# A change to a kernel

A Trainium2 kernel in raw Bass. Each change is traced through the code before it is run; then its result is given, and at the end why.

## The inputs

From the reference program:

~~~python
D_MODEL = 1024
BATCH = 1
SEQ = 256
DEPTH = 1
PLE_DIM = 256
HEAD_DIM = 64
FOX_HEADS = 8
RWKV_HEADS = 8
FOX_WIDTH = FOX_HEADS * HEAD_DIM
RWKV_WIDTH = RWKV_HEADS * HEAD_DIM
MIX_WIDTH = FOX_WIDTH + RWKV_WIDTH
Q_BLOCK = 128
DECAY_LORA = 64
ICLR_LORA = 64
GATE_LORA = 128
FOX_IN = 4 * FOX_WIDTH + FOX_HEADS
RWKV_IN = 3 * RWKV_WIDTH + DECAY_LORA + ICLR_LORA + GATE_LORA
IN_WIDTH = FOX_IN + RWKV_IN
FOX_SPLIT_IDX = (FOX_WIDTH, 2 * FOX_WIDTH, 3 * FOX_WIDTH, 4 * FOX_WIDTH)
RWKV_SPLIT_IDX = (RWKV_WIDTH, 2 * RWKV_WIDTH, 3 * RWKV_WIDTH,
                  3 * RWKV_WIDTH + DECAY_LORA, 3 * RWKV_WIDTH + DECAY_LORA + ICLR_LORA)
N_EXPERTS = 32
TOP_K = 4
EXPERT_FF = 1024
SWIGLU_LIMIT = 7.0
SWIGLU_ALPHA = 1.702
MOE_BLOCK = 256
NORM_EPS = 1e-6
GN_EPS = 64e-5
kernel_name = "fox_rwkv7_hybrid_moe_ple_block"
~~~

The reference program's inputs, by name, type and shape:

~~~text
x: float32 [1, 256, 1024]
p: float32 [1, 1, 256, 256]
mix_norm: float32 [1, 1024]
w_in: float32 [1, 1024, 3848]
fox_f_bias: float32 [1, 8]
fox_q_norm: float32 [1, 64]
fox_k_norm: float32 [1, 64]
rwkv_mu: float32 [1, 1792]
rwkv_w0: float32 [1, 512]
rwkv_w2: float32 [1, 64, 512]
rwkv_a0: float32 [1, 512]
rwkv_a2: float32 [1, 64, 512]
rwkv_g2: float32 [1, 128, 512]
rwkv_k_k: float32 [1, 512]
rwkv_k_a: float32 [1, 512]
rwkv_r_k: float32 [1, 8, 64]
rwkv_ln_w: float32 [1, 512]
rwkv_ln_b: float32 [1, 512]
w_out: float32 [1, 1024, 1024]
moe_norm: float32 [1, 1024]
w_router: float32 [1, 1024, 32]
b_router: float32 [1, 32]
w_gu: float32 [1, 32, 1024, 2048]
b_gu: float32 [1, 32, 2048]
w_down: float32 [1, 32, 1024, 1024]
b_down: float32 [1, 32, 1024]
ple_norm: float32 [1, 1024]
w_ple_gate: float32 [1, 1024, 1024]
w_ple_proj: float32 [1, 256, 1024]
final_norm: float32 [1024]
~~~

## The kernel

This version passes the check below. Parts that the changes do not touch are left out, as marked.

~~~python
from contextlib import ExitStack
import concourse.bass as bass
from concourse import mybir
F32 = mybir.dt.float32
F16 = mybir.dt.float16
I32 = mybir.dt.int32
ALU = mybir.AluOpType
ACT = mybir.ActivationFunctionType
AX = mybir.AxisListType
P = 128
D = 1024
SEQ = 256
TB = SEQ // P
KD = D // P
PLE = 256
HD = 64
NHEAD = 8
NJ = NHEAD * HD // P
CH = 64
NC = SEQ // CH
NE = 32
TOPK = 4
FF = 1024
KF = FF // P
LIMIT = 7.0
# ... lines 26 to 28 left out
DECAY = 0.6065306597126334
SLOTS = 64
NCH = SEQ // SLOTS
# ... lines 32 to 40 stand in the diff
ZP = [(RW0 + 3 * FOXW, 256), (RW0 + FOXW, PW), (RW0, PW), (RW0 + 2 * FOXW, PW),
      (0, PW), (FOXW, PW), (3 * FOXW, PW), (2 * FOXW, PW)]
Z_PIECE = [0] * 2 + [1] * 4 + [2] * 4 + [3] * 4 + [4] * 4 + [5] * 4 + [6] * 4
NZ = len(Z_PIECE)
N_SHIFT = 14
Z_DONE = [2, 6, 10, 14, 18, 22, 26, NZ + 3]
# ... lines 47 to 49 left out
        out[name] = (at, at + n)
        at += n
    return out, at
# ... lines 53 to 59 stand in the diff
LEVELS = range(1, 6)
_heads = iter([("sc", 0), ("sc", 1)]
              + [x for h in range(NHEAD) for x in [("pt", h), ("o", h)] + [("sc", h + 2)] * (h + 2 < NHEAD)])
def take(n):
    return [x for _, x in zip(range(n), _heads)]
# ... lines 65 to 74 left out
PE_STEPS = ([f"hT{k}" for k in range(KD)] + ["z0", "z1"] + [f"z{n}" for n in range(2, 7)] + ["uwua"]
# ... lines 76 to 109 left out
DVE_STEPS = (["init", "rstd0", "hn0", "rstd1", "hn1"] + [f"hT{k}" for k in range(0, KD, 2)]
             + [f"sh{n}" for n in range(6)] + ["ksq", "scan"] + [f"sh{n}" for n in range(6, 10)] + ["kmax", "kk", "bprod"]
             + [f"sh{n}" for n in range(10, 14)] + ["tildes"]
             + mixv + ["cent", "vsq", "mix"] + [f"xo{g}" for g in range(4)]
             + [f"h2T{k}" for k in range(0, KD, 2)] + ["rs2", "h2"]
             + ["lg", "sel", "gr", "rr", "rrT", "valid", "oh", "tabs"])
# ... lines 116 to 122 stand in the diff
            return ctx.enter_context(nc.sbuf_tensor(name, shape, dt))
        def sem(name):
            return ctx.enter_context(nc.semaphore(name))
        PS = ctx.enter_context(nc.psum_tensor("PS", [P, 8, 512], F32))
        PSF = PS[:, :, :].rearrange("p b n -> p (b n)")
        ring = sb("ring", [P, NSLOT, KD * PW])
        con = sb("con", [P, NCONST])
        prm = sb("prm", [P, NPARAM])
        xq = sb("xq", [P, TB * D])
        hT = sb("hT", [P, KD, SEQ])
        B = sb("B", [P, 15, D])
        FG = sb("FG", [P, NJ, SEQ])
        FV = sb("FV", [P, TB, FOXW])
        rz = sb("rz", [P, 4, SEQ + 4])
        LZ = sb("LZ", [P, 2, SEQ])
        lora = sb("lora", [P, 2 * FOXW])
        wff = sb("wff", [P, KD, NHEAD])
        wr = sb("wr", [P, KD, NE])
        brt = sb("brt", [P, NE])
        S = sb("S", [P, 2, NJ * HD])
        XU = sb("XU", [P, 2, NJ * HD])
        WC = sb("WC", [P, NJ * NC])
        col = sb("col", [P, 32])
        epsc = sb("epsc", [P, 4])
# ... lines 147 to 154 stand in the diff
            a = PARAM[name][0] + i
            return prm[:, a:a + 1]
        def b4(i):
# ... lines 158 to 160 left out
        def bank(b, w=512):
            return PS[:, b, 0:w]
# ... lines 163 to 167 left out
        QT = xq[:, 0:D].rearrange("p (j t) -> p j t", j=NJ)
        KT = xq[:, D:2 * D].rearrange("p (j t) -> p j t", j=NJ)
        hn = B[:, 0:2, :]
        AR = B[:, 10:12, :].rearrange("p a n -> p (a n)").rearrange("p (g s c) -> p g s c", g=16, s=2)
        rzf = rz[:, :, :].rearrange("p a b -> p (a b)")[:, 0:1024]
# ... lines 173 to 179 stand in the diff
        wgate = B[:, 2:10, :].rearrange("p (q a) n -> p q (a n)", q=2)
        wproj = B[:, 0:2, :]
        pTt = B[:, 14, 0:512].rearrange("p (k t) -> p k t", k=2)
        gfin = B[:, 10, :]
        ht2 = hT[:, :, :].rearrange("p a b -> p (a b)")
# ... lines 185 to 198 stand in the diff
        tmp8 = rzf[0:8, 0:768].rearrange("p (s t) -> p s t", s=3)
        R = fv2[:, 0:24 * NE].rearrange("p (s e) -> p s e", e=NE)
# ... lines 201 to 213 stand in the diff
        s_bt = sem("expert_bias_landed")
        s_tail = sem("tail_weights_landed")
        s_pe = sem("tensor_steps_done")
        s_dve = sem("vector_steps_done")
# ... lines 218 to 235 stand in the diff
        s_tdve = sem("tail_vector_steps_done")
        s_tact = sem("tail_scalar_steps_done")
        s_out = sem("output_stored")
        def value(names):
            return {n: i + 1 for i, n in enumerate(names)}
        pe_at = value(PE_STEPS)
        dve_at, act_at = value(DVE_STEPS), value(ACT_STEPS)
# ... lines 243 to 257 left out
        block = ctx.enter_context(nc.Block())
        @block.sync
        def _(sp):
            for b in range(TB):
                sp.dma_start(xs[:, b, :], t["x"][:, b * D:(b + 1) * D]).then_inc(s_x[b], 16)
            sp.dma_start(con[:, :], t["con"]).then_inc(s_in, 16)
            sp.dma_start(prm[:, :], t["prm"]).then_inc(s_in, 16)
            def piece(n, src, cols):
                sp.dma_start(ring[:, n % NSLOT, 0:KD * cols], src).then_inc(s_slot[n % NSLOT], 16)
            for n in range(NSLOT):
                piece(n, t[f"wz{n}"], ZP[n][1])
                if n == 0:
                    sp.dma_start(lora[:, :], t["lora"]).then_inc(s_aux, 16)
# ... lines 271 to 313 stand in the diff
                sp.wait_ge(s_tdve, tdve_at[f"out{g}"])
                sp.dma_start(out[:, b, cols], xs[:, b, cols]).then_inc(s_out, 16)
            sp.wait_ge(s_out, 16 * 4)
        @block.tensor
        def _(pe):
            def fin(mm, name):
                finish(mm, "pe", name)
            ident = c_("ident")
            blk = c_("blk")
# ... lines 323 to 329 left out
            pe.wait_ge(s_act, act_at[f"hT{KD - 1}"])
            pe.wait_ge(s_dve, dve_at[f"hT{KD - 2}"])
            def z(n, halves=(0, 1)):
                if n >= 4 and 0 in halves:
                    pe.wait_ge(s_act, act_at[f"z{n - 4}"])
                    if n == NZ - 1:
                        pe.wait_ge(s_act, act_at["qrs"])
                    elif n == NZ:
                        pe.wait_ge(s_act, act_at["krs"])
                piece = Z_PIECE[n] if n < NZ else 7
                first = n >= NZ or n == 0 or Z_PIECE[n - 1] != piece
                if first and n != NZ:
                    pe.wait_ge(s_slot[piece % NSLOT], 16 * (piece // NSLOT + 1))
# ... lines 343 to 365 left out
            pe.wait_ge(s_act, act_at["lz"])
            pe.wait_ge(s_aux, 64)
            for j in range(NJ):
                cols = slice((j % 2) * SEQ, (j % 2 + 1) * SEQ)
# ... lines 370 to 375 left out
            pe.wait_ge(s_act, act_at["swaa"])
# ... lines 377 to 393 left out
            for n in range(10, 18):
                if n == 16:
                    pe.wait_ge(s_dve, dve_at["sh13"])
                    pe.wait_ge(s_act, act_at["g"])
# ... lines 398 to 400 left out
            pe.wait_ge(s_act, act_at["nk"])
# ... lines 402 to 404 left out
            def matrices(kind):
# ... lines 406 to 408 left out
                elif kind == "kp":
                    pe.wait_ge(s_act, act_at["vp"])
                    fin(per_head(4, blocks(1), eye), "kp0")
                elif kind == "ma":
                    pe.wait_ge(s_act, act_at["kp"])
# ... lines 414 to 420 left out
                elif kind == "qss":
                    pe.wait_ge(s_dve, dve_at["qsq"])
                    pe.wait_ge(s_act, act_at[f"z{NZ - 2}"])
# ... lines 424 to 427 left out
            def level(kind, k):
# ... lines 429 to 431 left out
                elif kind == "t":
                    pe.wait_ge(s_act, act_at[f"q{k}"])
                    fin(per_head(6, blocks(14), blocks(4)), f"t{k}")
                else:
                    pe.wait_ge(s_act, act_at[f"q{k}"])
                    fin(per_head(4, blocks(4), blocks(14)), f"tt{k}")
            def head(kind, h):
                j, rows = h // 2, slice(64 * (h % 2), 64 * (h % 2) + 64)
                dec = slice(rows.start, rows.start + 40)
                if kind == "sc":
                    pe.wait_ge(s_dve, dve_at[f"ck{h}"])
                    if h == 0:
                        pe.wait_ge(s_act, act_at[f"z{NZ + 2}"])
# ... lines 445 to 453 left out
                else:
                    pe.wait_ge(s_act, act_at[f"pt{h}"])
# ... lines 456 to 462 left out
            def state(kind, c):
# ... lines 464 to 484 left out
                elif kind == "u":
                    pe.wait_ge(s_act, act_at[f"x{c}"])
# ... lines 487 to 490 left out
                else:
                    if c:
                        pe.wait_ge(s_act, act_at[f"y{c - 1}"])
# ... lines 494 to 515 left out
            pe.wait_ge(s_act, act_at[f"y{NC - 1}"])
            sums(4, b4(8), "mean")
            pe.wait_ge(s_dve, dve_at[f"o{NHEAD - 1}"])
            pe.wait_ge(s_slot[4], 32)
# ... lines 520 to 523 left out
            pe.wait_ge(s_slot[5], 32)
# ... lines 525 to 530 left out
            for k in range(KD):
                if k >= 4:
                    if k % 2:
                        pe.wait_ge(s_act, act_at[f"h2T{k - 4}"])
                    else:
                        pe.wait_ge(s_dve, dve_at[f"h2T{k - 4}"])
# ... lines 537 to 539 left out
            pe.wait_ge(s_act, act_at[f"h2T{KD - 1}"])
            pe.wait_ge(s_dve, dve_at[f"h2T{KD - 2}"])
# ... lines 542 to 556 left out
            for b in range(TB):
                mm = pe.transpose(PS[:, 3, b * P:(b + 1) * P], rows4(12 + 4 * b), ident)
            fin(mm, "grT")
            for b in range(TB):
                mm = pe.matmul(PS[:, 4, 0:1], SEL4[:, b, :], c_("ones")[:, 0:1], start=(b == 0), stop=(b == 1))
            fin(mm, "count")
            pe.wait_ge(s_dve, dve_at["valid"])
            fin(pe.matmul(PS[:, 5, 0:1], c_("tri"), col[:, 20:21], start=True, stop=True), "pos")
            pe.wait_ge(s_dve, dve_at["oh"])
            pe.wait_ge(s_act, act_at["grT"])
            for b in range(TB):
                mm = pe.matmul(PS[:, 6, b * 64:b * 64 + IW], RRT[:, b * P:(b + 1) * P], OH, start=True, stop=True)
            fin(mm, "ri")
# ... lines 570 to 576 stand in the diff
                    pe.matmul(bank(2 * q + b), GRT[0:NE, b * P:(b + 1) * P], bdn[:, q * 512:(q + 1) * 512],
                              start=True, stop=True)
            pe.wait_ge(s_bd, 16)
            start_sums(0)
            pe.wait_ge(s_dve, dve_at["tabs"])
# ... lines 582 to 591 stand in the diff
                    for q in range(2):
                        rows = slice(64 * q, 64 * q + 64)
                        mm = pe.matmul(bank(2 * q + b), GTs[rows, b * P:(b + 1) * P], ysb[rows, :],
                                       start=False, stop=False, skip_group_check=True)
                mm.then_inc(s_scat, 1)
            def project(g):
                b, q = g // 2, g % 2
                for k in range(2):
# ... lines 600 to 653 stand in the diff
            project(3)
            pe.wait_ge(s_ysb, last_item + 2)
            pe.wait_ge(s_gt, last_item + 2)
            scatter()
            project(1)
            for b in range(TB):
                pe.wait_ge(s_tdve, tdve_at[f"x3{b}"])
                for k in range(KD):
                    mm = pe.transpose(PS[:, b + 2 * (k // 4), k % 4 * P:(k % 4 + 1) * P],
                                      xs[:, b, k * P:(k + 1) * P], ident)
                finish(mm, "tpe", f"t{b}")
            finish(project(0), "tpe", "pp")
            for b in range(TB):
                pe.wait_ge(s_tact, tact_at[f"hT{b}"])
                pe.wait_ge(s_tdve, tdve_at[f"hT{b}"])
                for q in range(2):
                    w = wgate[:, q, :].rearrange("p (k c) -> p k c", k=KD)
                    for k in range(KD):
# ... lines 672 to 681 stand in the diff
            def link(ins):
                chain[0] += 1
                ins.then_inc(s_al, 1)
                act.wait_ge(s_al, chain[0])
            def fin(ins, name):
                finish(ins, "act", name)
            def pe_done(name):
                act.wait_ge(s_pe, pe_at[name])
            eps = epsc[:, 0:1]
            act.wait_ge(s_dve, dve_at["init"])
            for b in range(TB):
# ... lines 693 to 695 left out
                act.wait_ge(s_act, act_at[f"ssq{b}"])
# ... lines 697 to 701 left out
            def z(n):
# ... lines 703 to 713 left out
                elif n == NZ:
                    act.wait_ge(s_dve, dve_at["kn"])
                    fin(act.activation(tmp8[:, 0, :], PS[0:NHEAD, n % 4, 0:SEQ], ACT.Identity,
                                       bias=p_("fb")[0:NHEAD, :]), f"z{n}")
# ... lines 718 to 726 left out
            for j in range(NJ):
                cols = slice((j % 2) * SEQ, (j % 2 + 1) * SEQ)
# ... lines 729 to 750 left out
            for kind, n in MIX_ORDER:
                if kind == "z":
                    z(n)
                    if n == NZ:
                        act.wait_ge(s_dve, dve_at["ffabs"])
                        fin(act.activation(tmp8[:, 1, :], tmp8[:, 1, :], ACT.Exp, scale=-1.0), "ffe")
                        act.wait_ge(s_act, act_at["ffe"])
                        fin(act.activation(tmp8[:, 1, :], tmp8[:, 1, :], ACT.Ln, bias=1.0), "ffl")
                elif kind in ("bp", "kp"):
                    i, b0 = {"bp": (6, 6), "kp": (7, 4)}[kind]
# ... lines 761 to 777 left out
                elif kind == "pt":
# ... lines 779 to 781 left out
                    fin(act.activation(lzf, PS[:, 2, 0:3 * P], ACT.Copy), f"pt{n}")
                elif kind == "x":
                    pe_done(f"x{n}")
                    fin(act.activation(XU[:, 0, :], PS[:, 4, 0:256], ACT.Copy), f"x{n}")
                elif kind == "y":
                    pe_done(f"y{n}")
                    fin(act.activation(b4(8)[:, :, n * CH:(n + 1) * CH],
# ... lines 789 to 803 stand in the diff
            for b in range(TB):
                ins = act.activation(H2[:, b, :], xs[:, b, :], ACT.Square, accum_out=col[:, b:b + 1])
# ... lines 806 to 815 stand in the diff
            fin(ins, "lex")
            pe_done("grT")
# ... lines 818 to 845 stand in the diff
                src = xs[:, b, cols]
                w = src.shape[-1]
                fin_t(act.activation(ring[:, n // 4, (n % 4) * D:(n % 4) * D + w], src, ACT.Square,
                                     accum_out=col[:, n:n + 1]), name)
            for b in range(TB):
                act.wait_ge(s_tpe, tpe_at[f"t{b}"])
                for k in range(4, KD):
                    ins = act.activation(hT[:, k, b * P:(b + 1) * P], PS[:, 2 + b, (k - 4) * P:(k - 3) * P], ACT.Copy,
                                         scale=p_("ple", k))
                fin_t(ins, f"hT{b}")
                squares(b, b, slice(0, D), f"ssq{b}")
# ... lines 857 to 859 left out
            for g in range(4):
                b, q = g // 2, g % 2
                act.wait_ge(s_tpe, tpe_at[f"gate{g}"])
                fin_t(act.activation(H3[:, b, q * PW:(q + 1) * PW], bank(2 * q + b), ACT.Sigmoid,
                                     scale=col[:, 4 + b:5 + b]), f"gate{g}")
                act.wait_ge(s_tdve, tdve_at[f"x4{g}"])
                squares(6 + g, b, slice(q * PW, (q + 1) * PW), f"sq{g}")
                if q:
                    act.wait_ge(s_tdve, tdve_at[f"sum{b}"])
                    fin_t(act.activation(col[:, 12 + b:13 + b], col[:, 10 + b:11 + b], ACT.Sqrt, bias=eps,
                                         scale=1.0 / D), f"sd{b}")
        @block.vector
        def _(v):
            chain = [0]
            def link(ins):
                chain[0] += 1
                ins.then_inc(s_vl, 1)
                v.wait_ge(s_vl, chain[0])
            def fin(ins, name):
                finish(ins, "dve", name)
                v.wait_ge(s_dve, dve_at[name])
            def pe_done(name):
                v.wait_ge(s_pe, pe_at[name])
            def act_done(name):
                v.wait_ge(s_act, act_at[name])
            def tt(o, a, b, op):
                return v.tensor_tensor(o, a, b, op)
# ... lines 887 to 961 left out
            for kind, n in MIX_ORDER:
# ... lines 963 to 1037 left out
                elif kind == "d":
# ... lines 1039 to 1043 left out
                    w = WC[:, :].rearrange("p (j c) -> p j c", j=NJ)[:, :, n:n + 1].to_broadcast([P, NJ, HD])
                    fin(tt(nxt, nxt, w, ALU.mult), f"s{n}")
            pe_done("mean")
            fin(v.scalar_tensor_tensor(out=B[:, 8, :], in0=two(4), scalar=-1.0 / HD, in1=B[:, 8, :],
                                       op0=ALU.mult, op1=ALU.add), "cent")
            fin(tt(B[:, 1, :], B[:, 8, :], B[:, 8, :], ALU.mult), "vsq")
            act_done("gsd")
            link(tt(B[:, 8, :], B[:, 8, :], B[:, 1, :], ALU.mult))
            for j in range(NJ):
                ins = v.tensor_scalar(b4(8)[:, j, :], b4(8)[:, j, :], p_("ln_w", j), p_("ln_b", j), ALU.mult, ALU.add)
# ... lines 1054 to 1065 stand in the diff
                q, b = g // 2, g % 2
                dst = xs[:, b, q * 512:(q + 1) * 512]
                fin(tt(dst, bank(g), dst, ALU.add), f"xo{g}")
# ... lines 1069 to 1075 stand in the diff
            for b in range(TB):
                ins = v.scalar_tensor_tensor(out=H2[:, b, :], in0=xs[:, b, :], scalar=col[:, 4 + b:5 + b], in1=gmoe,
                                             op0=ALU.mult, op1=ALU.mult)
            fin(ins, "h2")
            pe_done("logits")
            v.wait_ge(s_aux, 64)
            for b in range(TB):
                ins = v.scalar_tensor_tensor(out=R[:, b, :], in0=PS[:, 0, b * NE:(b + 1) * NE],
                                             scalar=col[:, 4 + b:5 + b], in1=brt[:, :], op0=ALU.mult, op1=ALU.add)
# ... lines 1085 to 1120 left out
            link(v.scalar_tensor_tensor(out=RT, in0=PS[:, 1, 0:2 * NE].rearrange("p (b e) -> p b e", b=TB), scalar=FAR,
                                        in1=SEL, op0=ALU.add, op1=ALU.mult))
            for b in range(TB):
                ins = tt(R[:, 4 + 4 * b:8 + 4 * b, :], RT[:, b, :].unsqueeze(1).to_broadcast([P, NCH, NE]),
                         c_("far").rearrange("p (c e) -> p c e", c=NCH), ALU.add)
            fin(ins, "rr")
            pe_done("rrT")
            fin(v.tensor_copy(RRT, PS[:, 2, 0:SEQ]), "rrT")
            pe_done("count")
            fin(v.tensor_scalar(col[:, 20:21], PS[:, 4, 0:1], c_("thr"), None, ALU.is_gt), "valid")
# ... lines 1131 to 1142 stand in the diff
                return T[:, i, b:b + 1] if isinstance(i, int) else T[:, bass.ds(i, 1), b]
            def select(i):
# ... lines 1145 to 1203 stand in the diff
            def fin_t(ins, name):
                finish(ins, "tdve", name)
                v.wait_ge(s_tdve, tdve_at[name])
            v.wait_ge(s_scat, last_item + 2)
            for b in range(TB):
                for q in range(2):
                    dst = xs[:, b, q * PW:(q + 1) * PW]
                    ins = tt(dst, bank(2 * q + b), dst, ALU.add)
# ... lines 1212 to 1220 left out
            for g in range(4):
                b, q = g // 2, g % 2
                cols = slice(q * PW, (q + 1) * PW)
# ... lines 1224 to 1227 left out
                if q:
# ... lines 1229 to 1233 left out
                    for q2 in range(2):
                        cols = slice(q2 * PW, (q2 + 1) * PW)
# ... lines 1236 to 1266 left out
def kernel(**inputs):
# ... lines 1268 to 1274 left out
    def cols(w):
# ... lines 1276 to 1281 left out
    for name, w in [("mix", cols(a["mix_norm"][0])), ("moe", cols(a["moe_norm"][0])), ("ple", cols(a["ple_norm"][0])),
# ... lines 1283 to 1285 left out
                    ("ln_w", cols(a["rwkv_ln_w"][0])), ("ln_b", cols(a["rwkv_ln_b"][0])),
                    ("qn", np.tile(a["fox_q_norm"][0], 2)[:, None]), ("kn", np.tile(a["fox_k_norm"][0], 2)[:, None])]:
        prm[:, PARAM[name][0]:PARAM[name][1]] = w
    prm[0:NHEAD, PARAM["fb"][0]] = a["fox_f_bias"][0]
    w_in = a["w_in"][0]
    host = {"x": chunks(a["x"][0]), "con": constants(np), "prm": prm,
            "lora": np.concatenate([np.concatenate([a["rwkv_w2"][0], a["rwkv_a2"][0]], 0), a["rwkv_g2"][0]], 1),
            "wff": chunks(w_in[:, 4 * FOXW:4 * FOXW + NHEAD]), "wr": chunks(a["w_router"][0]),
            "brt": rep(a["b_router"]), "gmoe": rep(a["moe_norm"]), "gfin": rep(a["final_norm"]),
            "pT": chunks(a["p"][0, 0].T), "wproj": chunks(a["w_ple_proj"][0]),
            "wo": np.stack([chunks(a["w_out"][0][:, q * PW:(q + 1) * PW]) for q in range(2)]),
# ... lines 1297 to 1306 stand in the diff
    for name, w in host.items():
        w = np.ascontiguousarray(w)
        arrays[f"in_{name}"] = w
        t[name] = nc.dram_tensor(f"in_{name}", w.shape, mybir.dt.from_np(w.dtype), kind="ExternalInput").ap()
    out = nc.dram_tensor("out_0", (SEQ, D), F32, kind="ExternalOutput").ap()
    fox_rwkv7_moe_ple(nc, t, out.rearrange("(b p) d -> p b d", p=P))
    r = run(nc, [arrays], core_ids=[0])
    return r.results[0]["out_0"].reshape(1, SEQ, D)
~~~

## The check

Each version is built for the chip and then run in the instruction-level simulator with its race detector on. The run must end, and the outputs must be finite and agree with the reference within bounds. A version can fail by a data race, a semaphore race, a deadlock, NaN or inf, wrong values, a read of memory that it has not written, or a refusal by the build. The simulator fills memory that was never written with NaN and refuses most reads of bytes that still belong to an earlier tile.

## Change 1, to the kernel above

~~~diff
--- before.py
+++ after.py
@@ -32,9 +32,6 @@
 NITEM = NE + SEQ * TOPK // SLOTS
 IW = NITEM + 1
 NSLOT = 6
-NRAW = 3
-WSCALE = 64.0
-MARKS = 3
 PW = 512
 FAR = 1000.0
 FOXW, RW0 = NHEAD * HD, 4 * NHEAD * HD + NHEAD
@@ -53,7 +50,7 @@
 CONST, NCONST = layout([("ident", P), ("blk", P), ("inclT", CH), ("strictT", CH), ("m0", CH)]
                        + [(f"m{k}T", CH) for k in range(6)]
                        + [("eye", CH), ("causal", 3 * P), ("reset", SEQ), ("tri", P), ("ones", SEQ),
-                          ("iota_s", 2 * SLOTS), ("delta", NHEAD), ("iota_i", IW), ("thr", 1), ("eval", 1),
+                          ("iota_s", 2 * SLOTS), ("delta", NHEAD), ("iota_i", IW), ("thr", 1), ("eval", P),
                           ("far", P)])
 PARAM, NPARAM = layout([("mix", KD), ("moe", KD), ("ple", KD), ("mu", N_SHIFT), ("w0", NJ), ("a0", NJ), ("k_k", NJ),
                         ("k_a", NJ), ("r_k", NJ), ("ln_w", NJ), ("ln_b", NJ), ("qn", 1), ("kn", 1), ("fb", 1)])
@@ -116,7 +113,7 @@
 ACT_STEPS = (["ssq0", "sd0", "ssq1", "sd1"] + [f"hT{k}" for k in range(1, KD, 2)]
              + [f"z{n}" for n in range(6)] + ["lz", "z6", "swaa"] + [f"z{n}" for n in range(7, 10)] + ["nk", "exps", "g"]
              + [f"z{n}" for n in range(10, 18)] + ["vp"] + mixa
-             + ["gsd"] + [f"h2T{k}" for k in range(1, KD, 2)] + ["ssq2", "sd2", "hh", "lex", "grT"])
+             + ["gsd"] + [f"h2T{k}" for k in range(1, KD, 2)] + ["ssq2", "sd2", "lex", "grT"])
 def fox_rwkv7_moe_ple(nc, t, out):
     with ExitStack() as ctx:
         def sb(name, shape, dt=F32):
@@ -147,8 +144,7 @@
         EI = sb("EI", [1, 64], I32)
         RI = sb("RI", [P, IW, TB])
         GI = sb("GI", [P, IW, TB])
-        bcur = sb("bcur", [P, 16])
-        bT = FG[:, :, :].rearrange("p a b -> p (a b)")[:, 0:NE * 16].rearrange("p (e n) -> p e n", n=16)
+        bT = FG[:, :, :].rearrange("p a b -> p (a b)")[0:2 * NE, :]
         def c_(name):
             return con[:, CONST[name][0]:CONST[name][1]]
         def p_(name, i=0):
@@ -173,7 +169,7 @@
         att = rz[:, :, :].rearrange("p a b -> p (a b)")[:, 0:768].rearrange("p (s n) -> p s n", s=2)
         lzf = LZ[:, :, :].rearrange("p a b -> p (a b)")[:, 0:384]
         mixT = hT
-        H2 = B[:, 10:12, :]
+        H2 = B[:, 12:14, :]
         H3 = B[:, 12:14, :]
         h2T = B[:, 0:2, :].rearrange("p a n -> p (a n)").rearrange("p (k t) -> p k t", k=KD)
         gmoe = B[:, 14, :]
@@ -185,14 +181,11 @@
         bdn = ht2[0:NE, 0:D]
         e_g, e_s, e_l, e_act = (ht2[:, 512 * a:512 * a + 512] for a in range(4))
         fv2 = FV[:, :, :].rearrange("p a b -> p (a b)")
-        def half(ap):
-            return ap.bitcast(F16)
-        HH = half(B[:, 12, :]).rearrange("p (b d) -> p b d", b=TB)
-        HL = half(B[:, 13, :]).rearrange("p (b d) -> p b d", b=TB)
-        xh, xl, ah, al = (half(fv2[:, a:a + 256]) for a in (0, 256, 512, 768))
-        PM = half(rzf[:, 0:TB * SLOTS // 2]).rearrange("p (b t) -> p b t", b=TB)
+        xT, aT = fv2[:, 0:512], fv2[:, 512:1024]
+        PM = rzf[:, 0:TB * SLOTS].rearrange("p (b t) -> p b t", b=TB)
         PG = rzf[:, 128:128 + 2 * TB * SLOTS].rearrange("p (b t) -> p b t", b=TB)
         GTs = rzf[:, 512:768]
+        OHB = rzf[0:2 * NE, 768:768 + SLOTS]
         ysb = B[:, 11, 0:512]
         zpad = B[:, 11, 512:1024]
         CQ, CK, CKh = lora[:, 0:SEQ], lora[:, SEQ:2 * SEQ], lora[:, 2 * SEQ:3 * SEQ]
@@ -201,13 +194,13 @@
         RRT, GRT = lora[:, 0:SEQ], lora[:, SEQ:2 * SEQ]
         SEL4 = lora[:, 2 * SEQ:3 * SEQ].rearrange("p (b n) -> p b n", b=TB)
         OH = lora[:, 768:768 + IW]
+        EF = lora[:, 848:848 + IW]
         TOP = lora[:, 832:848].rearrange("p (b n) -> p b n", b=TB)
         GTEQ = LZ[:, 0, 0:192]
         s_x = [sem(f"x{b}_landed") for b in range(TB)]
         s_in = sem("constants_landed")
         s_aux = sem("small_weights_landed")
         s_slot = [sem(f"slot{i}_landed") for i in range(NSLOT)]
-        s_hl = sem("low_parts_of_x")
         s_bd = sem("b_down_landed")
         s_x2 = sem("x_again_landed")
         s_gm = sem("moe_gain_landed")
@@ -218,18 +211,19 @@
         s_act = sem("scalar_steps_done")
         s_vl = sem("vector_op_done")
         s_al = sem("scalar_op_done")
-        s_hi = sem("high_parts_split")
-        s_lo = sem("low_parts_split")
         s_used = sem("expert_pieces_used")
         s_sel = sem("selection_built")
+        s_ohb = sem("expert_one_hot_built")
         s_gath = sem("tokens_gathered")
-        s_xh = sem("gathered_high_parts")
-        s_xl = sem("gathered_low_parts")
+        s_xT = sem("gathered_tokens_in_sbuf")
         s_gtp = sem("gate_matrix_transposed")
         s_gt = sem("gate_matrix_in_sbuf")
         s_glu = sem("glu_clamped")
         s_sig = sem("glu_sigmoid_done")
         s_eact = sem("expert_activation_done")
+        s_atp = sem("activation_transposed")
+        s_atv = sem("first_half_of_transpose_in_sbuf")
+        s_ata = sem("second_half_of_transpose_in_sbuf")
         s_ysb = sem("expert_output_in_sbuf")
         s_scat = sem("expert_output_added")
         s_tpe = sem("tail_tensor_steps_done")
@@ -271,43 +265,52 @@
                     sp.dma_start(wff[:, :, :], t["wff"].rearrange("p (k n) -> p k n", k=KD)).then_inc(s_aux, 16)
                     sp.dma_start(wr[:, :, :], t["wr"].rearrange("p (k n) -> p k n", k=KD)).then_inc(s_aux, 16)
                     sp.dma_start(brt[:, :], t["brt"]).then_inc(s_aux, 16)
-            for n, slot, before in ((6, 0, 1), (7, 1, 5), (8, 4, 17), (9, 5, 21)):
-                sp.wait_ge(s_pe, pe_at[f"z{before}"])
-                src = t[f"wz{n}"] if n < len(ZP) else t["wo"][n - len(ZP)]
-                sp.dma_start(ring[:, slot, :], src).then_inc(s_slot[slot], 16)
-            for q, before in ((0, 25), (1, NZ + 2), (2, 9)):
-                sp.wait_ge(s_pe, pe_at[f"z{before}"])
+            def first_item(q):
                 sp.dma_start(ring[:, q, :], t["we"][0, q]).then_inc(s_slot[q], 16)
+            def after(n):
+                sp.wait_ge(s_pe, pe_at[f"z{n}"])
+            after(1)
+            piece(6, t["wz6"], PW)
+            after(5)
+            piece(7, t["wz7"], PW)
+            after(9)
+            first_item(2)
+            after(13)
+            first_item(3)
+            after(17)
+            sp.dma_start(ring[:, 4, :], t["wo"][0]).then_inc(s_slot[4], 16)
+            after(21)
+            sp.dma_start(ring[:, 5, :], t["wo"][1]).then_inc(s_slot[5], 16)
+            after(25)
+            first_item(0)
+            after(NZ + 2)
+            first_item(1)
             sp.wait_ge(s_pe, pe_at[f"sc{NHEAD - 1}"])
             sp.dma_start(xq[:, :], t["x"]).then_inc(s_x2, 16)
             sp.wait_ge(s_dve, dve_at[f"o{NHEAD - 1}"])
-            sp.dma_start(bT.rearrange("p e n -> p (e n)"), t["bT"]).then_inc(s_bt, 16)
+            sp.dma_start(bT, t["bT"]).then_inc(s_bt, 16)
             sp.wait_ge(s_pe, pe_at[f"y{NC - 1}"])
             sp.dma_start(gmoe, t["gmoe"]).then_inc(s_gm, 16)
             sp.wait_ge(s_dve, dve_at["mix"])
             for q in range(2):
                 sp.dma_start(wgate[:, q, :], t["wgate"][q]).then_inc(s_tail, 16)
-            def first_item(q):
-                sp.wait_ge(s_lo, q - 2)
-                sp.dma_start(ring[:, q - 3, :], t["we"][0, q]).then_inc(s_slot[q - 3], 16)
-            first_item(3)
+            sp.wait_ge(s_pe, pe_at["xo1"])
             first_item(4)
             sp.wait_ge(s_pe, pe_at["xo3"])
+            first_item(5)
             sp.dma_start(bdn, t["bdn"]).then_inc(s_bd, 16)
             sp.wait_ge(s_dve, dve_at["lg"])
-            sp.wait_ge(s_hl, 1)
             sp.dma_start(pTt.rearrange("p k t -> p (k t)"), t["pT"]).then_inc(s_tail, 16)
             sp.dma_start(gfin, t["gfin"]).then_inc(s_tail, 16)
             sp.dma_start(wproj.rearrange("p a n -> p (a n)"), t["wproj"]).then_inc(s_tail, 16)
-            first_item(5)
             sp.wait_ge(s_dve, dve_at["tabs"])
             last_item = sp.value_load(EI[0:1, NITEM + 1:NITEM + 2], min_val=NE - 1, max_val=NITEM - 1)
             with sp.Fori(0, last_item) as i:
                 e = sp.value_load(EI[0:1, bass.ds(i + 1, 1)], min_val=0, max_val=NE - 1)
                 for q in range(6):
-                    sp.wait_ge(s_lo, 6 * i + (q + 4))
-                    sp.dma_start(ring[:, q % NRAW, :], t["we"][bass.ds(e, 1), q, :, :].rearrange("a p n -> (a p) n"))\
-                        .then_inc(s_slot[q % NRAW], 16)
+                    sp.wait_ge(s_used, 6 * i + (q + 1))
+                    sp.dma_start(ring[:, q, :], t["we"][bass.ds(e, 1), q, :, :].rearrange("a p n -> (a p) n"))\
+                        .then_inc(s_slot[q], 16)
             for g in range(4):
                 b, q = g // 2, g % 2
                 cols = slice(q * PW, (q + 1) * PW)
@@ -570,7 +573,7 @@
             for b in range(TB):
                 mm = pe.matmul(PS[:, 7, b * 64:b * 64 + IW], GRT[:, b * P:(b + 1) * P], OH, start=True, stop=True)
             fin(mm, "gi")
-            pe.matmul(PS[0:1, 1, 0:IW], c_("eval"), OH, start=True, stop=True)
+            pe.matmul(PS[:, 1, 0:IW], c_("eval"), OH, start=True, stop=True)
             fin(pe.matmul(PS[0:1, 1, NITEM + 1:NITEM + 2], col[:, 20:21], c_("ones")[:, 0:1], start=True, stop=True), "ei")
             def start_sums(b):
                 for q in range(2):
@@ -582,10 +585,9 @@
             def gather(n):
                 pe.wait_ge(s_sel, n)
                 for k in range(KD):
-                    for a, src in enumerate((HH, HL)):
-                        for b in range(TB):
-                            mm = pe.matmul(PS[:, 6, k * SLOTS:(k + 1) * SLOTS], src[:, b, k * P:(k + 1) * P],
-                                           PM[:, b, :], start=(a + b == 0), stop=(a + b == 2))
+                    for b in range(TB):
+                        mm = pe.matmul(PS[:, 6, k * SLOTS:(k + 1) * SLOTS], H2[:, b, k * P:(k + 1) * P], PM[:, b, :],
+                                       start=(b == 0), stop=(b == TB - 1))
                 mm.then_inc(s_gath, 1)
             def scatter():
                 for b in range(TB):
@@ -600,54 +602,53 @@
                     mm = pe.matmul(bank(4 + g), pTt[:, k, b * P:(b + 1) * P], wproj[:, k, q * 512:(q + 1) * 512],
                                    start=(k == 0), stop=(k == 1))
                 return mm
-            def parts(q):
-                w = half(ring[:, NRAW + q % NRAW, :]).rearrange("p (s k c) -> p s k c", s=2, k=KD)
-                return w[:, 0], w[:, 1]
-            pe.wait_ge(s_hl, 1)
+            LANDED = (2, 2, 1, 1, 2, 2)
+            def product(i, q, bank_, lhs, first):
+                w = ring[:, q, :].rearrange("p (k h c) -> p k h c", k=4, h=2)
+                pe.wait_ge(s_slot[q], 16 * i + 16 * (LANDED[q] + 1))
+                for k in range(4):
+                    for h in range(2):
+                        mm = pe.matmul(PS[64 * h:64 * h + 64, bank_, :], lhs(4 * (q % 2) + k), w[:, k, h, :],
+                                       start=(first and k == 0), stop=(q % 2 == 1 and k == 3))
+                mm.then_inc(s_used, 1)
+            def x_of(k):
+                return xT[:, k * SLOTS:(k + 1) * SLOTS]
+            def act_of(k):
+                a = k % 4 * P + k // 4 * SLOTS
+                return aT[:, a:a + SLOTS]
             gather(1)
             start_sums(1)
-            for n in range(MARKS):
-                mm = pe.matmul(bank(4), half(zpad[:, 0:64]), half(zpad[:, 0:256]), start=True, stop=True)
-                mm.then_inc(s_used, 1)
+            pe.wait_ge(s_bt, 16)
             last_item = pe.value_load(EI[0:1, NITEM + 1:NITEM + 2], min_val=NE - 1, max_val=NITEM - 1)
             def item(i, last=False):
-                pe.wait_ge(s_xl, i + 1)
+                pe.wait_ge(s_ohb, i + 1)
+                pe.wait_ge(s_xT, i + 1)
+                for h in range(2):
+                    for s in range(2):
+                        pe.matmul(PS[64 * h:64 * h + 64, 6 + s, :], OHB[NE * s:NE * s + NE, :],
+                                  bT[NE * s:NE * s + NE, 512 * h:512 * h + 512], start=True, stop=False)
                 for q in range(4):
-                    wh, wl = parts(q)
-                    pe.wait_ge(s_lo, 6 * i + (q + 1))
-                    for f in range(4):
-                        n = (q % 2) * 4 + f
-                        o = PS[:, 6 + q // 2, n * SLOTS:(n + 1) * SLOTS]
-                        cols = slice(f * P, (f + 1) * P)
-                        for k in range(KD):
-                            slots = slice(k * SLOTS, (k + 1) * SLOTS)
-                            pe.matmul(o, wh[:, k, cols], xh[:, slots], start=(k == 0), stop=False)
-                            pe.matmul(o, wh[:, k, cols], xl[:, slots], start=False, stop=False)
-                            mm = pe.matmul(o, wl[:, k, cols], xh[:, slots], start=False, stop=(k == KD - 1))
-                    mm.then_inc(s_used, 1)
-                pe.wait_ge(s_glu, i + 1)
-                if not last:
-                    gather(i + 2)
+                    product(i, q, 6 + q // 2, x_of, False)
                 pe.wait_ge(s_ysb, i + 1)
                 pe.wait_ge(s_gt, i + 1)
                 scatter()
+                pe.wait_ge(s_glu, i + 1)
                 for b in range(TB):
                     mm = pe.transpose(PS[:, 5, b * P:(b + 1) * P], PG[:, b, :], ident)
                 mm.then_inc(s_gtp, 1)
+                pe.wait_ge(s_eact, i + 1)
+                for c in range(4):
+                    mm = pe.transpose(PS[:, 7, c * P:(c + 1) * P], e_act[:, c * P:(c + 1) * P], ident)
+                mm.then_inc(s_atp, 1)
                 if last:
                     pe.wait_ge(s_tail, 80)
                     project(2)
-                pe.wait_ge(s_eact, i + 1)
+                else:
+                    gather(i + 2)
+                pe.wait_ge(s_atv, i + 1)
+                pe.wait_ge(s_ata, i + 1)
                 for q in range(4, 6):
-                    wh, wl = parts(q)
-                    pe.wait_ge(s_lo, 6 * i + (q + 1))
-                    o = PS[64 * (q - 4):64 * (q - 4) + 64, 4, :]
-                    for k in range(KF):
-                        slots = slice(k * SLOTS, (k + 1) * SLOTS)
-                        pe.matmul(o, ah[:, slots], wh[:, k, :], start=(k == 0), stop=False)
-                        pe.matmul(o, ah[:, slots], wl[:, k, :], start=False, stop=False)
-                        mm = pe.matmul(o, al[:, slots], wh[:, k, :], start=False, stop=(k == KF - 1))
-                    mm.then_inc(s_used, 1)
+                    product(i, q, 4, act_of, q == 4)
             with pe.Fori(0, last_item) as i:
                 item(i)
             item(last_item, last=True)
@@ -672,10 +673,6 @@
                         mm = pe.matmul(bank(2 * q + b), hT[:, k, b * P:(b + 1) * P], w[:, k, :],
                                        start=(k == 0), stop=(k == KD - 1))
                     finish(mm, "tpe", f"gate{2 * b + q}")
-        @block.gpsimd
-        def _(pool):
-            pool.wait_ge(s_act, act_at["hh"])
-            pool.tensor_tensor(HL, H2, HH, ALU.subtract).then_inc(s_hl, 1)
         @block.scalar
         def _(act):
             chain = [0]
@@ -789,15 +786,6 @@
                                        PS[:, 6, 0:256].rearrange("p (j t) -> p j t", j=NJ), ACT.Copy), f"y{n}")
             pe_done("var")
             fin(rsqrt(B[:, 1, :], two(6), epsc[:, 1:2]), "gsd")
-            def high(i, q):
-                act.wait_ge(s_slot[q % NRAW], 32 * i + (16 * ((2, 2, 1)[q % NRAW] + q // NRAW + 1)))
-                if not isinstance(i, int):
-                    act.wait_ge(s_used, 6 * i + (q + MARKS - 2))
-                act.activation(half(ring[:, NRAW + q % NRAW, 0:2048]), ring[:, q % NRAW, :], ACT.Copy,
-                               scale=WSCALE).then_inc(s_hi, 1)
-            high(0, 0)
-            pe_done("xo1")
-            high(0, 1)
             for k in range(1, KD, 2):
                 pe_done(f"h2T{k}")
                 fin(act.activation(h2T[:, k, :], PS[:, 4 + k % 4, 0:SEQ], ACT.Copy, scale=p_("moe", k)), f"h2T{k}")
@@ -806,10 +794,6 @@
             fin(ins, "ssq2")
             act.wait_ge(s_act, act_at["ssq2"])
             fin(act.activation(col[:, 2:4], col[:, 0:2], ACT.Sqrt, bias=eps, scale=1.0 / D), "sd2")
-            high(0, 2)
-            act.wait_ge(s_dve, dve_at["h2"])
-            fin(act.activation(HH[:, :, :].rearrange("p b d -> p (b d)"), H2.rearrange("p b d -> p (b d)"), ACT.Copy),
-                "hh")
             act.wait_ge(s_dve, dve_at["lg"])
             for b in range(TB):
                 ins = act.activation(R[:, 20 + b, :], R[:, b, :], ACT.Exp, bias=col[:, 10 + b:11 + b])
@@ -818,28 +802,23 @@
             fin(act.activation(GRT, PS[:, 3, 0:SEQ], ACT.Copy), "grT")
             def gathered(n):
                 act.wait_ge(s_gath, n)
-                act.activation(xh, bank(6), ACT.Copy).then_inc(s_xh, 1)
-            def output(n):
-                act.wait_ge(s_used, n)
-                act.activation(ysb, bank(4), ACT.Copy, scale=1.0 / WSCALE).then_inc(s_ysb, 1)
+                act.activation(xT, bank(6), ACT.Copy).then_inc(s_xT, 1)
             gathered(1)
+            act.wait_ge(s_gt, 1)
+            act.activation(ysb, zpad, ACT.Copy).then_inc(s_ysb, 1)
             last_item = act.value_load(EI[0:1, NITEM + 1:NITEM + 2], min_val=NE - 1, max_val=NITEM - 1)
             def item(i, last=False):
-                output(6 * i + MARKS)
-                high(i, 3)
                 act.wait_ge(s_glu, i + 1)
                 act.activation(e_s, e_g, ACT.Sigmoid, scale=SALPHA).then_inc(s_sig, 1)
-                high(i, 4)
-                high(i, 5)
+                act.wait_ge(s_atp, i + 1)
+                act.activation(aT[:, 256:512], PS[:, 7, 256:512], ACT.Copy).then_inc(s_ata, 1)
                 if not last:
-                    act.wait_ge(s_used, 6 * i + (4 + MARKS))
                     gathered(i + 2)
-                    for q in range(3):
-                        high(i + 1, q)
+                act.wait_ge(s_used, 6 * i + 6)
+                act.activation(ysb, bank(4), ACT.Copy).then_inc(s_ysb, 1)
             with act.Fori(0, last_item) as i:
                 item(i)
             item(last_item, last=True)
-            output(6 * last_item + (6 + MARKS))
             def fin_t(ins, name):
                 finish(ins, "tact", name)
             def squares(n, b, cols, name):
@@ -1054,12 +1033,6 @@
             link(ins)
             link(tt(B[:, 8, :], B[:, 8, :], B[:, 0, :], ALU.add))
             fin(tt(mixT[:, NJ:2 * NJ, :], b4(8), b4(5), ALU.mult), "mix")
-            def low(i, q):
-                hi, lo = (half(ring[:, NRAW + q % NRAW, a:a + 2048]) for a in (0, 2048))
-                v.wait_ge(s_hi, 6 * i + (q + 1))
-                v.scalar_tensor_tensor(out=lo, in0=ring[:, q % NRAW, :], scalar=WSCALE, in1=hi,
-                                       op0=ALU.mult, op1=ALU.subtract).then_inc(s_lo, 1)
-            low(0, 0)
             v.wait_ge(s_x2, 16)
             for g in range(4):
                 pe_done(f"xo{g}")
@@ -1069,7 +1042,6 @@
             for k in range(0, KD, 2):
                 pe_done(f"h2T{k}")
                 fin(v.tensor_scalar(h2T[:, k, :], PS[:, 4 + k % 4, 0:SEQ], p_("moe", k), None, ALU.mult), f"h2T{k}")
-            low(0, 1)
             act_done("sd2")
             fin(v.reciprocal(col[:, 4:6], col[:, 2:4]), "rs2")
             v.wait_ge(s_gm, 16)
@@ -1131,12 +1103,12 @@
             pe_done("pos")
             link(v.tensor_copy(col[:, 21:22], PS[:, 5, 0:1]))
             fin(v.tensor_scalar(OH, c_("iota_i"), col[:, 21:22], col[:, 20:21], ALU.is_equal, ALU.mult), "oh")
-            v.wait_ge(s_hl, 1)
             v.memset(zpad, 0.0)
             v.memset(GTs, 0.0).then_inc(s_gt, 1)
             pe_done("ei")
             v.tensor_copy(RI[:, :, :], PS[:, 6, 0:128].rearrange("p (b i) -> p i b", b=TB)[:, 0:IW, :])
             v.tensor_copy(GI[:, :, :], PS[:, 7, 0:128].rearrange("p (b i) -> p i b", b=TB)[:, 0:IW, :])
+            v.tensor_copy(EF, PS[:, 1, 0:IW])
             v.tensor_copy(EI[0:1, 0:NITEM + 1], PS[0:1, 1, 0:NITEM + 1])
             fin(v.tensor_scalar(EI[0:1, NITEM + 1:NITEM + 2], PS[0:1, 1, NITEM + 1:NITEM + 2], -1.0, None, ALU.add), "tabs")
             def tab(T, i, b):
@@ -1145,59 +1117,36 @@
                 for b in range(TB):
                     ins = v.tensor_scalar(PM[:, b, :], c_("iota_s")[:, 0:SLOTS], tab(RI, i, b), None, ALU.is_equal)
                 ins.then_inc(s_sel, 1)
-            def gathered(n):
-                v.wait_ge(s_xh, n)
-                tt(xl, bank(6), xh, ALU.subtract).then_inc(s_xl, 1)
+            def one_hot(i):
+                e = EF[0:2 * NE, i:i + 1] if isinstance(i, int) else EF[0:2 * NE, bass.ds(i, 1)]
+                v.tensor_scalar(OHB, c_("eval")[0:2 * NE, 0:SLOTS], e, None, ALU.is_equal).then_inc(s_ohb, 1)
             select(0)
-            low(0, 2)
-            gathered(1)
-            v.wait_ge(s_bt, 16)
+            one_hot(0)
             base = chain[0]
-            LINKS = 6
             last_item = v.value_load(EI[0:1, NITEM + 1:NITEM + 2], min_val=NE - 1, max_val=NITEM - 1)
             def item(i, last=False):
-                e = v.value_load(EI[0:1, bass.ds(i, 1)], min_val=0, max_val=NE - 1)
-                n = [0]
-                def link_i(ins):
-                    n[0] += 1
-                    ins.then_inc(s_vl, 1)
-                    v.wait_ge(s_vl, LINKS * i + (base + n[0]))
-                def bias(a, o, b0):
-                    return v.scalar_tensor_tensor(
-                        out=o.rearrange("p (k t) -> p k t", k=KD), in0=bank(b0).rearrange("p (k t) -> p k t", k=KD),
-                        scalar=1.0 / WSCALE, in1=bcur[:, a:a + KD].unsqueeze(2).to_broadcast([P, KD, SLOTS]),
-                        op0=ALU.mult, op1=ALU.add)
-                v.tensor_copy(bcur[:, :].unsqueeze(1), bT[:, bass.ds(e, 1), :])
                 v.wait_ge(s_gath, i + 1)
                 if not last:
                     select(i + 1)
                 for b in range(TB):
-                    ins = v.tensor_scalar(PG[:, b, :], c_("iota_s"), tab(RI, i, b), tab(GI, i, b),
-                                          ALU.is_equal, ALU.mult)
-                link_i(ins)
-                v.wait_ge(s_used, 6 * i + (2 + MARKS))
-                link_i(bias(0, e_g, 6))
-                v.tensor_scalar(e_g, e_g, LIMIT, None, ALU.min).then_inc(s_glu, 1)
-                low(i, 3)
+                    v.tensor_scalar(PG[:, b, :], c_("iota_s"), tab(RI, i, b), tab(GI, i, b),
+                                    ALU.is_equal, ALU.mult)
+                v.wait_ge(s_used, 6 * i + 2)
+                if not last:
+                    one_hot(i + 1)
+                v.tensor_scalar(e_g, bank(6), LIMIT, None, ALU.min).then_inc(s_glu, 1)
                 v.wait_ge(s_sig, i + 1)
                 tt(e_s, e_g, e_s, ALU.mult)
-                low(i, 4)
-                v.wait_ge(s_used, 6 * i + (4 + MARKS))
-                link_i(bias(KD, e_l, 7))
-                link_i(v.tensor_scalar(e_l, e_l, LIMIT, -LIMIT, ALU.min, ALU.max))
-                link_i(v.scalar_tensor_tensor(out=e_act, in0=e_l, scalar=1.0, in1=e_s, op0=ALU.add, op1=ALU.mult))
-                link_i(v.tensor_copy(ah, e_act))
-                tt(al, e_act, ah, ALU.subtract).then_inc(s_eact, 1)
-                low(i, 5)
-                if not last:
-                    gathered(i + 2)
+                v.wait_ge(s_used, 6 * i + 4)
+                v.tensor_scalar(e_l, bank(7), LIMIT, -LIMIT, ALU.min, ALU.max).then_inc(s_vl, 1)
+                v.wait_ge(s_vl, i + (base + 1))
+                v.scalar_tensor_tensor(out=e_act, in0=e_l, scalar=1.0, in1=e_s, op0=ALU.add, op1=ALU.mult)\
+                    .then_inc(s_eact, 1)
                 v.wait_ge(s_gtp, i + 1)
                 v.wait_ge(s_scat, i + 1)
                 v.tensor_copy(GTs, PS[:, 5, 0:SEQ]).then_inc(s_gt, 1)
-                if not last:
-                    for q in range(3):
-                        low(i + 1, q)
-                assert n[0] == LINKS, n
+                v.wait_ge(s_atp, i + 1)
+                v.tensor_copy(aT[:, 0:256], PS[:, 7, 0:256]).then_inc(s_atv, 1)
             with v.Fori(0, last_item) as i:
                 item(i)
             item(last_item, last=True)
@@ -1297,10 +1246,10 @@
             "wgate": np.stack([chunks(a["w_ple_gate"][0][:, q * PW:(q + 1) * PW]) for q in range(2)])}
     for n, (c0, w) in enumerate(ZP):
         host[f"wz{n}"] = chunks(w_in[:, c0:c0 + w])
-    gu = a["w_gu"][0].reshape(NE, KD, P, 4, PW).transpose(0, 3, 2, 1, 4).reshape(NE, 4, P, KD * PW)
-    dn = a["w_down"][0].reshape(NE, KF, P, 2, PW).transpose(0, 3, 2, 1, 4).reshape(NE, 2, P, KF * PW)
+    gu = a["w_gu"][0].reshape(NE, 2, 4, P, 2, FF).transpose(0, 4, 1, 3, 2, 5).reshape(NE, 4, P, 4 * FF)
+    dn = a["w_down"][0].reshape(NE, 2, 4, P, D).transpose(0, 1, 3, 2, 4).reshape(NE, 2, P, 4 * D)
     host["we"] = np.concatenate([gu, dn], 1)
-    host["bT"] = np.ascontiguousarray(a["b_gu"][0].reshape(NE, 16, P).transpose(2, 0, 1).reshape(P, NE * 16))
+    host["bT"] = np.concatenate([a["b_gu"][0][:, 0:FF], a["b_gu"][0][:, FF:]], 0)
     host["bdn"] = a["b_down"][0]
     nc = bacc.Bacc("TRN2", target_bir_lowering=False, num_devices=1)
     arrays, t = {}, {}
~~~

### Trace

1. Hunks in order.
 - Constants: NRAW, WSCALE and MARKS go; `eval` widens from 1 to P columns; step "hh" goes.
 - Buffers: `bcur` goes. bT becomes 64 rows of FG. H2 moves to B[12:14]. xT and aT fill fv2, PM becomes fp32, OHB is rzf 768:832, EF is lora 848:897.
 - Semaphores: the hi/lo ones go; s_ohb, s_xT, s_atp, s_atv and s_ata arrive.
 - SP: ring slots become six direct fp32 slots, with a new prefetch order and expert loop.
 - PE: "ei" becomes 128 rows wide; gather, product and item are rewritten, with bias entering by matmul.
 - The gpsimd block goes; ACT and DVE items are rewritten; host layouts of we and bT change.

2. Space. In bytes per partition:
 - ring 98304, con 2362*4 = 9448, prm 276, xq and hT 16384, B 61440;
 - FG and FV 8192, rz 4160, LZ 2048, lora 4096, wff+wr+brt 1408;
 - S and XU 4096, WC+col+epsc 208, EI 256, RI+GI 784.
 The sum is 211100, against about 208 KiB = 212992. It fits with about 1,700 to spare.

3. Do slot counts agree with LANDED?
 - Slots 0 and 1: initial, piece 6 or 7, first item = 48 = 16*(2+1).
 - Slots 2 and 3: initial and first item = 32 = 16*(1+1).
 - Slots 4 and 5: initial, wo, first item = 48.
 Item i adds 16*i. Overwrites wait for the last reader: z1, z5, z9, z13, z17, z21, z25 and NZ+2 match Z_DONE. Slot 4 waits for xo1 and slot 5 for xo3, after wo is used. In the loop SP waits `6 * i + (q + 1)` on s_used, and product(i, q) makes exactly that increment.

4. Are layouts right?
 - gu becomes (expert, s, half, p, k, ff), so q = 2s+half. Product uses bank 6+q//2 and x chunk 4*(q%2)+k; the row is k*1024 + h*512 + c, matching `p (k h c)`.
 - Slots land on partitions 64h..64h+63, with ff half h.
 - Transposing e_act's column block c gives ff c*128+p in columns 0-63 and 512+c*128+p in 64-127. act_of(5) gives a = 128+64, ff 640+p, which is chunk 5.
 - dn is (half, p, k, d), and output half h lands on rows 64h of bank 4. Scatter pairs ysb rows 64q with bank 2q+b. This agrees.

5. Bias. OHB rows 0-31 select gate rows of bT and rows 32-63 linear rows, so eval must repeat modulo 32 over rows. OH uses (c e) rows, which fits p % NE, but the fill of the wider eval is left out. If all columns repeat, PS[:, 1, 0:49] holds the expert index on every partition, and OHB is one-hot in both halves. Each half's bias start clears its own two quadrants; gate products run with first=False and accumulate, as the Trainium skill's PSUM page says. K=32 operands share start partitions 0 or 32. The two row tiles go to different banks (6 and 7), so that page's row-tile collision does not arise.

6. Bank 1: the second "ei" matmul writes only row 0, column 49, with start, after the table matmul. It clears bits, not data, so columns 0-48 survive. start_sums(1) overwrites bank 1 only after `tabs`, by which time EF and EI have been read.

7. Aliases.
 - H2 at B 12-13 replaces HH/HL; the Square scratch precedes sd2, which DVE awaits before writing h2. gather awaits s_sel, later on DVE. H3 is written only in the tail.
 - gfin and zpad no longer meet H2, so the removed s_hl waits have nothing left to guard.
 - xT covers R, whose readers precede select(0). bT keeps its wait on the last head.
 - e_g covers bdn, but DVE awaits s_used 2, after start_sums(1) in PE order.
 - EF follows TOP (832:848) and ends at 897.

8. First trip, i=0. s_ohb=1 from one_hot(0); s_xT=1; s_ysb=1 from zpad after s_gt=1. Four products give s_used=4. PE scatters zeros (s_scat=1), awaits s_glu=1 and transposes PG. DVE makes e_act after s_sig and s_used 4; PE transposes it (s_atp=1), then gathers 2 with PM ready at s_sel=2. DVE sets s_gt=2, then s_atv=1; ACT sets s_ata=1. Products 4 and 5 give s_used=6, and ACT sets s_ysb=2. No circle appears. With last_item=L, the sums are s_ysb=s_gt=L+2, which the post-loop scatter awaits.

9. Middle trip, WAR questions.
 - OHB is rewritten after s_used 6i+2, past both biases. PM is rewritten after s_gath i+1.
 - e_act is rewritten only after s_atp i+1. aT halves are rewritten after s_atp, which follows the former item's down products.
 - Bank 6: gather follows s_glu; the next bias follows s_xT. Bank 7: transposes follow s_eact; the next bias follows s_atv and s_ata.
 - Bank 4's next start follows s_ysb i+2; bank 5's follows s_gt i+2. GTs waits s_scat.
 - On DVE, e_g to e_s closes through s_sig, and e_l to e_act through `i + (base+1)` on s_vl, one increment per item.
 On the last trip project(2) into bank 6 follows s_glu, and project(3) into bank 7 follows both half copies.

10. Can ACT and DVE meet in one bank? Both await s_atp i+1; ACT then copies PS[:, 7, 256:512] and DVE PS[:, 7, 0:256]. Nothing orders the two reads. The PSUM page says two engines on one bank × quadrant collide on silicon, reads against reads included. DVE first copies GTs from bank 5, which shifts it but fixes no order. The bytes are disjoint and neither access writes, so it is not a conflicting-byte race. The Trainium skill does not say whether the simulator reports it. This doubt stays open.

11. Weighing. Slots, counts, layouts and reuse close. Open are the unseen eval fill and the unordered pair of bank 7 reads, the riskiest new access. Its data are protected against the next writer by `pe.wait_ge(s_atv, i + 1)` and `pe.wait_ge(s_ata, i + 1)`. The expectation is a pass, with a reported bank conflict the main alternative.

Verdict before the run: it passes the check (chance of passing: 64 in 100).

### Result

The version failed with a data race.

~~~text
PsumBankConflict: PSUM bank conflict (core 0): Activation READ(PS) and the earlier DVE READ(PS) both use PSUM bank 7, partitions 0-31, and nothing orders them: the earlier instruction is DVE instruction #263 and engine Activation is only synchronized with DVE instructions through #261.
Prior Instruction I-2897 : DVE TensorCopy wait:S[activation_transposed]>=R[DVE_tmp_2835] out=[dt.float32@FV_set+512:[[1024, 128], [1, 256]]] in=[dt.float32@PS_set+3584:[[4096, 128], [1, 256]]]  update:S[first_half_of_transpose_in_sbuf]++1
Current Instruction I-2214 : ACT Activation wait:S[activation_transposed]>=R[Activation_tmp_2209] out=[dt.float32@FV_set+768:[[1024, 128], [1, 256]]] in=[dt.float32@PS_set+3840:[[4096, 128], [1, 256]], 0, 1, 0] func=ActivationFunctionType.Copy  update:S[second_half_of_transpose_in_sbuf]++1
~~~

## Trying a fix

Step 10 found this pair and left it open. DVE #263 is the `aT[:, 0:256]` copy and the Activation instruction is the `aT[:, 256:512]` copy; both await only s_atp, while Activation knows DVE through #261. Disjoint columns do not help in one bank 7. A repair can order them; ACT awaiting s_atv suffices.

~~~diff
--- before.py
+++ after.py
@@ -812,4 +812,5 @@
                 act.activation(e_s, e_g, ACT.Sigmoid, scale=SALPHA).then_inc(s_sig, 1)
                 act.wait_ge(s_atp, i + 1)
+                act.wait_ge(s_atv, i + 1)
                 act.activation(aT[:, 256:512], PS[:, 7, 256:512], ACT.Copy).then_inc(s_ata, 1)
                 if not last:
~~~

ACT now reads bank 7 only after the DVE copy completes. The next DVE read of bank 7 already follows s_ata through PE. No circle forms: before s_atv, DVE needs s_gath, s_used, s_sig, its own s_vl, s_scat, s_gtp and s_atp, none of which needs this trip's s_ata. DVE alone raises s_atv, in order, so the count is safe. Space is unchanged. The hidden `eval` fill and later tail accesses remain the risk; a pass is more likely. Chance of passing: 85 in 100.

The patched version passed the check.

The run confirms that ordering the two reads is enough for the check, and that the `eval` fill left no wrong values; the patched version was not run on a chip. The wait on `s_atv` cures the fault without undoing the split: each engine still copies its half. It gives up the overlap of the two copies, and leaves Activation's wait on `s_atp` and PE's on `s_atv` implied by other waits. No printed place needs the same repair.

## Why change 1 failed

The deciding rule is in the Trainium skill's PSUM page: two engines on one bank and quadrant need an order, reads against reads and disjoint columns included. A shared wait orders each reader after PE, not one reader against the other.

Before the change, DVE was the only reader of bank 7 in the item, and the shared bank 6 was ordered by `v.wait_ge(s_xh, n)`.

A chip is exposed too: if the reads overlap in time, that page reports `PSUM_COLLISION` and mostly wrong data for a ScalarE read beside a VectorE read (this kernel on a chip: not run).

The trace in hindsight. Step 10 wrote "Nothing orders the two reads", then weakened it with "it is not a conflicting-byte race". It let the disjoint bytes and the lack of a write count against a fault, though the PSUM page it cited rules out both excuses.

Step 11 then ranked a certain lack of order as a mere alternative. The waits it cites, on `s_atv` and `s_ata`, order PE after each copy (its reads of `aT` and its next write of bank 7), not the two copies of one trip against each other. The patched version puts a wait on `s_atv` in the other reader, where it does order them.

Step 7 is loose in two places. R is `fv2[:, 0:24*NE]`, 768 columns, so it also overlaps the first half of `aT`. And `bdn` spans 1024 columns, so it covers `e_s` as well as `e_g`.

To carry over. When a change lets two engines access the same quadrant of one PSUM bank, reads included, check that semaphore waits order one access after the other, directly or through a third engine. A common wait on the TensorE producer does not order two readers, and disjoint columns do not excuse them.
